# A change to a kernel

A Trainium2 kernel in raw Bass. Each change is traced through the code before it is run; then its result is given, and at the end why.

## The inputs

From the reference program:

~~~python
D_MODEL = 1024
BATCH = 1
SEQ = 256
DEPTH = 2
D_FF = 2816
N_EVEN = (DEPTH + 1) // 2
N_ODD = DEPTH // 2
N_ADA = 9
EPS = 1e-6
NEG_INF = -1e30
Q_BLOCK = 128
CONV_WIDTH = 512
CONV_GROUPS = 8
CONV_TAPS = 3
MLA_HEADS = 8
MLA_NOPE = 64
MLA_ROPE = 32
MLA_V = 64
Q_LORA = 256
KV_LORA = 128
ROPE_THETA = 10000.0
HY_IN = 3 * CONV_WIDTH + Q_LORA + KV_LORA + MLA_ROPE
HY_MIX = CONV_WIDTH + MLA_HEADS * MLA_V
NSA_HEADS = 16
NSA_KV_HEADS = 2
NSA_GROUP = NSA_HEADS // NSA_KV_HEADS
NSA_DK = 64
CMP_BLOCK = 32
CMP_STRIDE = 16
CMP_HID = 128
SLC_BLOCK = 64
N_SEL = 8
WINDOW = 512
FORCE_SCORE = 1e4
NSA_KV_W = 2 * NSA_KV_HEADS * NSA_DK
NSA_IN = NSA_HEADS * NSA_DK + 3 * NSA_KV_W + 3 * NSA_HEADS
HEAD_DIM = 64
MEM_DIM = D_MODEL // 4
MEM_HEADS = MEM_DIM // HEAD_DIM
MEM_LEN = 256
FOX_DIM = D_MODEL - MEM_DIM
FOX_HEADS = FOX_DIM // HEAD_DIM
CONV_DIM = D_MODEL - MEM_DIM
CONV_WIDTH_2 = 31
D_FF_2 = ((8 * D_MODEL // 3 + 127) // 128) * 128
N_EXPERTS = 8
TOP_K = 2
DEPTH_3 = 1
def setup_inputs(seed=0):
    out = dict(first_inputs(seed))
    for name, value in second_inputs(seed + 1).items():
        if name != "x":
            out[name + "_2"] = value
    for name, value in third_inputs(seed + 2).items():
        if name != "x":
            out[name + "_3"] = value
    return out
def setup_inputs(seed=0):
    import zlib
    import numpy as np
    out = dict(_drawn_inputs(seed))
    spreads = {}
    factors = {'hy_q_norm': 7.921,
     'hy_kv_norm': 8.0,
     'nsa_cmp_pe': 3.291,
     'nsa_gate_b': 6.179,
     'norm_mix_2': 4.004,
     'norm_mem_2': 8.0,
     'g_mq_2': 8.0,
     'g_mk_2': 8.0,
     'fox_g_q_2': 5.473,
     'fox_g_k_2': 4.301,
     'conv_b_in_2': 5.188,
     'conv_ln_g_2': 2.843,
     'conv_ln_b_2': 3.45,
     'q_norm_g_3': 5.06,
     'k_norm_g_3': 4.608,
     'norm_xattn_g_3': 6.756,
     'norm_mem_g_3': 4.302,
     'xq_norm_g_3': 7.039,
     'xk_norm_g_3': 6.845,
     'conv_b_3': 36.603,
     'norm_ffn_g_3': 3.67}
    for name, (base, spread) in spreads.items():
        noise = np.random.default_rng([zlib.crc32(name.encode()), seed]).standard_normal(out[name].shape)
        drawn = base * np.exp(spread * noise) if base else spread * noise
        out[name] = __import__('jax').numpy.asarray(drawn.astype(out[name].dtype))
    for name, factor in factors.items():
        out[name] = (out[name] * factor).astype(out[name].dtype)
    return out
~~~

## The kernel

This version passes the check below. Parts that the changes do not touch are left out, as marked.

~~~python
from contextlib import ExitStack
import numpy as np
import concourse.bass as bass
from concourse import mybir
F32 = mybir.dt.float32
F32R = mybir.dt.float32r
BF16 = mybir.dt.bfloat16
I32 = mybir.dt.int32
ACT = mybir.ActivationFunctionType
ALU = mybir.AluOpType
AX = mybir.AxisListType.X
P = 128
# ... lines 13 to 119 left out
LOADS = ("cst", "small", "x", "mem", "pos", "rot3", "pool3", "mem3")
# ... lines 121 to 145 left out
class Net:
# ... lines 147 to 200 left out
    def lay(self):
# ... lines 202 to 214 left out
        self.s_ml2, self.s_mh2 = ar.take(8, S), ar.take(8, S)
# ... lines 216 to 326 left out
class Side:
    own = None
    def __init__(self, net, e):
        self.N, self.e, self.count = net, e, net.count
# ... lines 331 to 335 left out
    def wait_ge(self, sem, what):
        v = what if isinstance(what, int) else self.count.at(sem, what)
        if self.seen.get(sem, 0) < v:
            self.e.wait_ge(self.N.sem[sem], v)
            self.seen[sem] = v
# ... lines 341 to 363 left out
        N = self.N
# ... lines 365 to 380 left out
    def network(self):
        self.start()
        self.memory()
        for l in range(2):
            for j in range(2):
                key = ("ff", l, j)
                self.need_mod(l, 7 if j else 1)
                if (key, "n") != FIRST:
# ... lines 389 to 405 left out
FIRST = (("ff", 0, 0), "n")
# ... lines 407 to 416 left out
class Pe(Side):
# ... lines 418 to 433 left out
        before = self.held.get(bank)
# ... lines 435 to 523 left out
        N = self.N
# ... lines 525 to 534 left out
        N = self.N
# ... lines 536 to 542 left out
        N = self.N
# ... lines 544 to 555 left out
        N = self.N
# ... lines 557 to 590 left out
        N = self.N
# ... lines 592 to 659 left out
        N = self.N
# ... lines 661 to 679 left out
        N = self.N
# ... lines 681 to 709 left out
    def attend(self, parts, fill=None, late={}, order=None):
        N = self.N
# ... lines 712 to 747 left out
        def values(n):
            p, i = seq[n]
            sh = p.sh
            g, gi = divmod(i, sh.group)
            b = self.take((p.key, "o", g), ob[g % 2]) if gi == 0 else self.ps((p.key, "o", g))
            self.wait_ge("dve", (p.key, "pt", i))
            p.fns["vready"](i)
            for qb in range(2):
                mine = [(kb, c * P) for c, (q, kb) in enumerate(sh.cols) if q == qb]
                o = (qb * sh.group + gi) * sh.dv
                for x, (kb, c) in enumerate(mine):
                    sz = sh.blocks[qb][kb][1]
                    t = self.mm(b[:, o:o + sh.dv], PT[0:sz, n % 2, c:c + P], p.fns["v"](i, kb), x == 0, x == len(mine) - 1)
            t.then_inc(*self.up((p.key, "o", i), ("att", "o", self.heads + n)))
        for n in range(len(seq) + 2):
            if n < len(seq):
                scores(n)
            if fill is not None:
                next(fill, None)
            if 0 <= n - 1 < len(seq):
                flip(n - 1)
            if n >= 2:
                values(n - 2)
# ... lines 771 to 785 left out
    def hybrid(self):
        N = self.N
# ... lines 788 to 800 left out
        next(u2)
        self.spread("hyq")
        self.spread("hykv")
        next(u2)
# ... lines 805 to 828 left out
        def conv_side():
# ... lines 830 to 832 left out
            next(gb2)
# ... lines 834 to 840 left out
        def keys(h):
            return [N.h_kn2[h // 2] if h % 2 else N.h_kn[:, h // 2, :], N.h_kr4[h % 4]]
# ... lines 843 to 855 left out
    def nsa(self):
        N = self.N
# ... lines 858 to 935 left out
        def rest():
# ... lines 937 to 941 left out
            next(q1)
# ... lines 943 to 951 left out
            next(q3)
# ... lines 953 to 970 left out
            yield from out(0)
            yield from out(1)
            yield
            yield
            yield from out(2)
        def q(h):
            return [N.n_q[:, h // 2, :]]
        def branch(bi, k, n):
            def ready(h):
                self.wait_ge("act", ("nsa", "q", h // 4))
                self.wait_ge("act", ("nsa", n))
            o = 128 * (bi - 1)
            return Heads(("nsa", bi), NSA, at=16 * (bi - 1), q=q, k=lambda h: [k[h % 2][:, h // 8, :]],
                         v=lambda h, kb: N.n_vv[:, kb, o + (h // 8) * 64:o + (h // 8) * 64 + 64], ready=ready,
                         vready=lambda h: self.wait_ge("act", ("nsa", "vv", 1)))
        self.base = 0
        self.attend([branch(1, (N.n_ks, N.n_ks2), "ks"), branch(2, (N.n_kw, N.n_kw2), "kw")], rest(),
                    {18: lambda: turned(0, 5), 20: lambda: turned(1, 5), 26: lambda: turned(2, 5)}, BY_GROUP)
        self.base = 4
        self.span = 4
        turned(3)
        self.need_mod(1, 5)
        yield_all(out(3))
        self.new_x()
    def pair_stat(self, key):
        sq = self.N.gs[:, self.sq % 2, :]
        self.sq += 1
        self.stat(key, [sq[:, 0:S], sq[:, S:2 * S]], self.N.C("half"))
    def pair_rows(self, key):
        self.rows_of(key, 4)
    def pair_bcast(self, key):
        for k in range(2):
            self.bcast(key, self.N.C("ex")[:, k * P:(k + 1) * P], ("bc", k), k == 1)
    def direct(self, g, q):
        l, j = divmod(g, 18)
        b = self.take(("ada", g)) if q == 0 else self.ps(("ada", g))
        i, c = self.raw([(0, "ada_w", (l,), q * 256, 2, (j * 512, 512))])
        for k in range(2):
            w = self.N.ca[:, 2 * q + k:2 * q + k + 1].to_broadcast([P, P])
            t = self.mm(b, w, c[:, k * 512:(k + 1) * 512], q == 0 and k == 0, q == 3 and k == 1)
        t.then_inc(*self.up(("raw", i), *([("ada", g)] if q == 3 else [])))
    def skipped(self, g, q):
        l, j = divmod(g, 18)
        self.raws += 1
        self.count.raws.append([(0, "ada_w", (l,), q * 256, 2, (j * 512, 512))])
    def columns(self, a, b):
        for g, q in HEAD[a:b]:
            if g in DIRECT:
                self.direct(g, q)
            else:
                self.skipped(g, q)
    def column_sums(self, g):
        N = self.N
        b = self.take(("ada", g))
        self.wait_ge("dve", ("acc", g))
        for m in range(4):
            t = self.mm(b[:, m:m + 1], self.acc[:, g % 2, m * P:(m + 1) * P], N.ones[:, 0:1], True, True)
        t.then_inc(*self.up(("ada", g)))
    def memory(self):
        N = self.N
        self.base, self.span = 0, 7
        self.adan = 4
        self.heat(13)
        self.wait_ge("act", "consts")
        self.columns(0, 8)
        self.stat("mem", [N.s_tm[:, k, :] for k in range(8)])
        self.column_sums(2)
        self.stat(FIRST, [N.T[:, k, :] for k in range(8)])
        self.columns(8, 12)
        self.wait_ge("ld_cst", 16)
        self.wait_ge("act", "tables")
        self.spread(FIRST, 7)
        halves = ((N.s_mh, N.s_ml), (N.s_mh2, N.s_ml2))
        def key(i):
            self.lin(("mem", i, "k"), [(0, "w_mem_kv_2", (i,), 0, 8, (0, 256))], ("mem", i), hh=halves[i][0], hl=halves[i][1])
        key(0)
        self.columns(12, 16)
        key(1)
        self.column_sums(1)
        self.pair_stat("mk0")
        nats = [self.nat_steps(("mem", i, "v"), [(0, "w_mem_kv_2", (i,), 0, 8, (256, 256))], ("mem", i), hh=hh, hl=hl)
                for i, (hh, hl) in enumerate(halves)]
        next(nats[0])
        self.pair_rows("mk0")
        self.pair_stat("mk1")
        next(nats[0])
        self.pair_bcast("mk0")
        self.pair_rows("mk1")
        next(nats[1])
        self.pair_bcast("mk1")
        next(nats[1])
        self.mark(("stfree", self.row["mem"]))
        self.base, self.span = 4, 4
    def mem_heads(self, i, mq, mq2, mqkey):
        N = self.N
        def ready(h):
            self.wait_ge("dve", (mqkey, "h", h // 2))
            self.wait_ge("dve", (f"mk{i}", "h", h // 2))
        return Heads(("mem", i), MEM, at=12, q=lambda h: [mq2[h // 2] if h % 2 else mq[:, h // 2, :]],
                     k=lambda h: [N.m_mk[i][:, h // 2, :]],
                     v=lambda h, kb: N.m_mv[i][:, kb, h * 64:h * 64 + 64], ready=ready,
                     vready=lambda h: self.wait_ge("act", ("mem", i, "v", 1)))
    def fox(self):
        N = self.N
        self.fence()
        name = "fox_w_in_2"
        def lin(n, i):
            base = {"q": i * 256, "k": 768 + i * 256, "mq": 2316}[n]
            return self.lin_steps(("fox", n, i), [(0, name, (0,), 0, 8, (base, 256))], "fox")
        def val(i):
            return self.nat_steps(("fox", "v", i), [(0, name, (0,), 0, 8, (1536 + i * 256, 256))], "fox")
        i, whi, wlo = self.chunk([(0, name, (0,), 0, 8, (2304, 12))])
        b = self.take(("fox", "f"))
        for k in range(8):
            self.ready("fox", k)
            w = slice(k * 12, (k + 1) * 12)
            t = self.mm3(b[0:12, 0:S], whi[:, w], wlo[:, w], N.hh[:, k, :], N.hl[:, k, :], k == 0, k == 7)
        t.then_inc(*self.up(("fox", "f")))
        self.chunk_done()
        self.final_spread()
        k0, q0 = lin("k", 0), lin("q", 0)
        next(k0)
        b = self.take(("fox", "fT"))
        self.wait_ge("act", ("fox", "f"))
        for tb in range(2):
            t = self.tr(b[:, tb * 12:(tb + 1) * 12], N.x_ncT[0:12, tb * P:(tb + 1) * P])
        t.then_inc(*self.up(("fox", "fT")))
        yield_all(k0)
        next(q0)
        b = self.take(("fox", "cs"))
        self.wait_ge("dve", ("fox", "lf"))
        self.mm(b[:, 0:12], N.C("tri_in"), N.x_lf[:, 0, :], True, True)
        self.mm(b[:, 12:24], N.ones[:, :], N.x_lf[:, 0, :], True, False)
        self.mm(b[:, 12:24], N.C("tri_in"), N.x_lf[:, 1, :], False, True).then_inc(*self.up(("fox", "cs")))
        yield_all(q0)
        b = self.take(("fox", "ncT"))
        self.wait_ge("dve", ("fox", "cs"))
        self.tr(b[0:12, 0:P], N.x_cs[:, 0, :])
        self.tr(b[0:12, P:S], N.x_cs[:, 1, :]).then_inc(*self.up(("fox", "ncT")))
        self.wide_sum("fk0", N.C("pairs"), [N.x_sq["fk0"]])
        yield_all(lin("k", 1))
        self.wide_sum("fq0", N.C("pairs"), [N.x_sq["fq0"]])
        yield_all(lin("q", 1))
        self.wide_sum("fk1", N.C("pairs"), [N.x_sq["fk1"]])
        v0 = val(0)
        next(v0)
        self.wide_sum("fq1", N.C("pairs"), [N.x_sq["fq1"]])
        next(v0)
        next(v0, None)
        def rest():
            yield from val(1)
            yield from lin("k", 2)
            q2 = lin("q", 2)
            self.wide_sum("fk2", N.C("pairs"), [N.x_sq["fk2"]])
            next(q2)
            yield
            next(q2)
            next(q2, None)
            yield
            self.wide_sum("fq2", N.C("pairs"), [N.x_sq["fq2"]])
            v2 = val(2)
            next(v2)
            yield
            next(v2)
            next(v2, None)
            yield
            yield from lin("mq", 0)
            self.mark(("fox", "in"))
            self.base, self.span = 5, 1
            self.wide_sum("fm", N.C("pairs"), [N.x_sq["fm"]])
            out0 = self.out_steps("foxout", "fox_w_out_2", "foxo", 0)
            next(out0)
            yield
            next(out0)
            next(out0, None)
# ... lines 1146 to 1149 left out
        def turned(i, bank=None):
            part = ("foxat", "nat", i) if i < 3 else (("mem", 0), "nat", 0)
# ... lines 1152 to 1168 left out
    def conv_layer(self):
        N = self.N
# ... lines 1171 to 1197 left out
        self.to_T("cvT", N.T2, 768, 2, "cvo", 6, [(("mem", 1), "nat", 0)])
# ... lines 1199 to 1221 left out
        N = self.N
# ... lines 1223 to 1253 left out
    def second(self, ex):
        N = self.N
        Sel, SelF = N.o_Sel, N.o_Sel.bitcast(F32)
        G = N.moes[:, 6, :].rearrange("p (t e) -> p t e", t=2)
# ... lines 1258 to 1308 left out
    def gather(self, ex):
        N = self.N
        Sel, SelF = N.e_Sel, N.e_Sel.bitcast(F32)
        G = N.moes[:, 6, :].rearrange("p (t e) -> p t e", t=2)
# ... lines 1313 to 1332 left out
        N = self.N
# ... lines 1334 to 1398 left out
    def moba(self):
        N = self.N
# ... lines 1401 to 1421 left out
        next(v0)
# ... lines 1423 to 1446 left out
        def rest():
# ... lines 1448 to 1450 left out
            next(v1)
# ... lines 1452 to 1485 left out
    def cross(self):
        N = self.N
# ... lines 1488 to 1517 left out
        next(q3)
        def rest():
# ... lines 1520 to 1524 left out
            next(v1)
# ... lines 1526 to 1566 left out
class Act(Side):
# ... lines 1568 to 1570 left out
    def split_to(self, i):
        N = self.N
        while self.splits <= min(i, len(self.count.specs) - 1):
            c = self.splits
            self.splits += 1
            self.wait_ge(f"land{c % RING}", 16 * (c // RING + 1))
            if c >= HB:
                self.wait_ge("mm", ("chunk", c - HB))
                self.wait_ge("lo", c - HB + 1)
            else:
                for r in range(4 * c, 4 * c + 4):
                    self.wait_ge(self.count.raw_user(r), ("raw", r))
            self.e.activation(N.whi[:, c % HB, :], N.ring[:, c % RING, :], ACT.Copy).then_inc(N.sem["hi"], 1)
            self.count.tick("hi", ())
    def chunk(self):
        self.split_to(self.chunks + HB - 1)
# ... lines 1587 to 1593 left out
        N = self.N
# ... lines 1595 to 1601 left out
        N = self.N
# ... lines 1603 to 1617 left out
    def root(self, key, div, G=1, func=ACT.Sqrt):
        N = self.N
        st = N.st[:, self.take_row(key), 0:2 * G]
        if self.row[key] >= 4:
            self.wait_ge("mm", ("stfree", self.row[key] - 4))
        self.wait_ge("mm", (key, "ss"))
        if func == ACT.Sqrt:
            self.act(st, self.ps((key, "ss"))[:, 0:2 * G], ACT.Sqrt, (key, "sqrt"), ("free", (key, "ss")),
                     scale=1.0 / div, bias=N.C("eps"))
        else:
            self.act(st, self.ps((key, "ss"))[:, 0:2 * G], func, (key, "sqrt"), ("free", (key, "ss")), scale=1.0 / div)
# ... lines 1629 to 1632 left out
    def rows_out(self, key, G):
        n = self.take_rt(key)
        self.wait_ge("mm", (key, "rows"))
        self.wait_ge("dve", "zeros")
        if n >= 2:
            self.wait_ge("mm", ("rTfree", n - 2))
        self.act(self.N.rT[n % 2][0:G, :], self.ps((key, "rows"))[0:G, 0:S], ACT.Copy, (key, "rT"), ("free", (key, "rows")))
# ... lines 1640 to 1646 left out
    def norm(self, key, X, which, n=8, ready=None, T=None):
        N = self.N
        T = N.T if T is None else T
        self.squares(key, X, n, ready or self.ready_x, T)
        self.root(key, n * P)
# ... lines 1652 to 1654 left out
        N = self.N
# ... lines 1656 to 1659 left out
        N = self.N
# ... lines 1661 to 1692 left out
        N = self.N
# ... lines 1694 to 1732 left out
        N = self.N
# ... lines 1734 to 1747 left out
    def attend(self, parts, fill=None, late={}, order=None):
        N = self.N
# ... lines 1750 to 1754 left out
        for n, (p, i) in enumerate(in_order(parts, order)):
# ... lines 1756 to 1764 left out
            if fill is not None:
                next(fill, None)
# ... lines 1767 to 1772 left out
        N = self.N
# ... lines 1774 to 1777 left out
    def hybrid(self):
        N = self.N
# ... lines 1780 to 1798 left out
        self.root("hyq", 256)
        self.root("hykv", 128)
# ... lines 1801 to 1838 left out
        N = self.N
# ... lines 1840 to 1882 left out
            yield
            lin("q", 1)
            yield
            hidden(0)
            self.chunk()
            yield
            tokens(1)
            yield
            self.chunk()
            yield
            lin("q", 2)
            yield
            self.chunk()
            yield
            lin("q", 3)
            yield
            self.raws += 5
            hidden(1)
            yield
            self.wait_ge("dve", ("nsa", "cd"))
            p = N.n_p.rearrange("p a b c -> p (a b c)")
            self.act(p, p, ACT.Exp, ("nsa", "ce"))
            yield
            yield
            self.wait_ge("mm", ("nsa", "ct"))
            self.act(N.n_pt[0:120, :], self.ps(("nsa", "ct"))[0:120, 0:512], ACT.Copy, ("nsa", "cpt"), ("free", ("nsa", "ct")))
            yield
            yield
            yield
            for _ in range(2):
                self.chunk()
                yield
                yield
                yield
            yield
            yield
            self.chunk()
        def turned(g):
            self.wait_ge("mm", ("nsa", "in"))
            self.to_T("nsaT", 2, "nsao", 2 * g)
        self.attend([Heads(("nsa", bi), NSA, at=16 * (bi - 1)) for bi in (1, 2)], rest(),
                    {18: lambda: turned(0), 20: lambda: turned(1), 26: lambda: turned(2)}, BY_GROUP)
        self.to_T("nsaT", 2, "nsao", 6)
        self.need_mod(1, 5)
        self.chunk()
        self.new_x()
    def pair_squares(self, key, x, ready, *what):
        r = self.sq
        self.sq += 1
        self.sqs.append(key)
        if r >= 2:
            self.wait_ge("mm", (self.sqs[r - 2], "ss"))
        self.wait_ge(ready, *what)
        self.act(self.N.gs[:, r % 2, :], flat2(x), ACT.Square, (key, "sq", 0), (key, "sq", 1))
    def memory(self):
        N = self.N
        self.adan = 4
        ms = N.misc[:, 34:36]
        def upper(i, hh):
            gain = N.V("norm_mem_2", i)
            for k in range(8):
                self.act(hh[:, k, :], N.s_xm[:, k, :], ACT.Copy, (("mem", i), "hi", k), scale=gain[:, k:k + 1])
        def keys(i):
            self.copy_out(("mem", i, "k"), N.m_mk[i])
            self.pair_squares(f"mk{i}", N.m_mk[i], "act", ("mem", i, "k"))
        def key_root(i):
            key = f"mk{i}"
            st = N.st[:, self.take_row(key), :]
            self.wait_ge("mm", (key, "ss"))
            ss = self.ps((key, "ss"))
            self.act(st[:, 0:4], ss[:, 0:4], ACT.Sqrt, scale=1.0 / 64, bias=ms[:, 0:1])
            self.act(st[:, 4:8], ss[:, 4:8], ACT.Sqrt, (key, "sqrt"), ("free", (key, "ss")), scale=1.0 / 64, bias=ms[:, 1:2])
        def values(i):
            self.wait_ge("dve", ("mem", "rstd"))
            self.copy_nat(("mem", i, "v"), lambda tb: N.m_mv[i][:, tb, :], scale=N.st[:, self.row["mem"], :])
        self.wait_ge("ld_mem", 16)
        upper(0, N.s_mh)
        self.squares("mem", N.s_xm, 8, lambda k: None, N.s_tm)
        self.squares(FIRST, N.X, 8, lambda k: self.wait_ge("ld_x", 16), N.T)
        self.wait_ge("ld_cst", 16)
# ... lines 1963 to 1970 stand in the diff
        self.halves(FIRST, N.T, N.hh, 8, gain_of(N, ("mod", 0, 0))[1])
        self.split_to(3)
        self.wait_ge("act", ("mem", "ms"))
        keys(0)
        self.split_to(4)
        keys(1)
        key_root(0)
        self.rows_out("mk0", 4)
        self.split_to(5)
        key_root(1)
        self.rows_out("mk1", 4)
        values(0)
        values(1)
        self.chunks += 4
    def fox(self):
        N = self.N
        f = self.fence()
        self.wait_ge("mm", f)
        self.wait_ge("dve", f)
        self.wait_ge("act", f)
        self.scale("fox", N.X, ("V", "norm_mix_2", 0))
        self.chunk()
        self.wait_ge("mm", ("fox", "f"))
        self.wait_ge("dve", ("fox", "zero"))
        self.act(N.x_ncT[0:12, :], self.ps(("fox", "f"))[0:12, 0:S], ACT.Copy, ("fox", "f"), ("free", ("fox", "f")))
        self.wait_ge("mm", ("final", "bc"))
        self.act(N.xbc[:, :], self.ps(("final", "bc"))[:, 0:S], ACT.Copy, ("final", "xb"), ("free", ("final", "bc")))
        self.chunk()
        self.wait_ge("dve", ("fox", "abs"))
        y = flat2(N.x_cs)
        self.act(y, y, ACT.Exp, scale=-1.0)
        self.wait_ge("act", self.here())
        self.act(y, y, ACT.Ln, ("fox", "ln"), bias=N.ones[:, 0:1])
        def lin(n, i):
            d = {"q": N.x_q, "k": N.x_k, "mq": N.x_mq}[n][:, 2 * i:2 * i + 2, :]
            self.copy_out(("fox", n, i), d)
            key = "fm" if n == "mq" else f"f{n}{i}"
            m = FOX_NORMS.index(key)
            if m >= 3:
                self.wait_ge("dve", (FOX_NORMS[m - 3], "h", 1))
            self.wait_ge("act", ("fox", n, i))
            self.act(N.x_sq[key], flat2(d), ACT.Square, (key, "sq", 0), (key, "sq", 1))
        def val(i, tb):
            self.wait_ge("mm", (("fox", "v", i), tb))
            self.act(N.x_vn[:, tb, i * 256:(i + 1) * 256], self.ps((("fox", "v", i), tb))[:, 0:256], ACT.Copy,
                     ("fox", "v", i, tb), ("free", (("fox", "v", i), tb)))
        lin("k", 0)
        self.chunk()
        lin("q", 0)
        self.wait_ge("mm", ("fox", "ncT"))
        self.act(N.x_ncT[0:12, :], self.ps(("fox", "ncT"))[0:12, 0:S], ACT.Copy, ("fox", "ncT"), ("free", ("fox", "ncT")),
                 scale=-1.0)
        self.wide_root("fk0", 64, N.x_sq["fk0"])
        self.chunk()
        lin("k", 1)
        self.wide_root("fq0", 64, N.x_sq["fq0"])
        self.chunk()
        lin("q", 1)
        self.wide_root("fk1", 64, N.x_sq["fk1"])
        self.chunk()
        val(0, 0)
        self.wide_root("fq1", 64, N.x_sq["fq1"])
        val(0, 1)
        def rest():
            self.chunk()
            val(1, 0)
            yield
            val(1, 1)
            yield
            self.chunk()
            yield
            lin("k", 2)
            yield
            self.chunk()
            self.wide_root("fk2", 64, N.x_sq["fk2"])
            yield
            lin("q", 2)
            yield
            self.chunk()
            self.wide_root("fq2", 64, N.x_sq["fq2"])
            val(2, 0)
            yield
            val(2, 1)
            yield
            self.chunk()
            yield
            lin("mq", 0)
            yield
            self.chunk()
            self.wide_root("fm", 64, N.x_sq["fm"])
            yield
            yield
            self.chunk()
            yield
            yield
# ... lines 2066 to 2070 left out
        self.attend([Heads("foxat", FOX), Heads(("mem", 0), MEM, at=12)], rest(),
# ... lines 2072 to 2075 left out
    def conv_layer(self):
        N = self.N
# ... lines 2078 to 2118 left out
        self.attend([Heads(("mem", 1), MEM, at=12)], rest())
        self.to_T("cvT", 2, "cvo", 6)
        self.root("mean", 768, func=ACT.Copy)
        self.wait_ge("mm", "cv_mean")
        self.squares("cvln", N.c_acc, 6, lambda k: self.wait_ge("dve", ("cv", "d", k)), N.T)
        self.root("cvln", 768)
# ... lines 2125 to 2130 left out
    def moe(self):
        N = self.N
# ... lines 2133 to 2137 left out
        self.root("moe", 1024)
# ... lines 2139 to 2149 left out
        N = self.N
# ... lines 2151 to 2196 left out
        N = self.N
# ... lines 2198 to 2234 left out
    def moba(self):
        N = self.N
# ... lines 2237 to 2258 left out
        self.root("mbk0", 64, 4)
        self.chunk()
        nat("v", 0, 0)
        self.rows_out("mbk0", 4)
        self.root("mbq0", 64, 4)
        nat("v", 0, 1)
        self.rows_out("mbq0", 4)
        self.chunk()
        lin("k", 1)
        self.root("mbk1", 64, 4)
        self.chunk()
        lin("q", 1)
        self.rows_out("mbk1", 4)
        self.root("mbq1", 64, 4)
        def rest():
            self.chunk()
            self.rows_out("mbq1", 4)
# ... lines 2276 to 2304 left out
    def cross(self):
        N = self.N
# ... lines 2307 to 2324 left out
        self.root("x3", 1024)
# ... lines 2326 to 2375 left out
class Dve(Side):
# ... lines 2377 to 2392 left out
    def split_to(self, i):
        N = self.N
        while self.splits <= min(i, len(self.count.specs) - 1):
            c = self.splits
            self.splits += 1
            self.wait_ge("hi", c + 1)
            if c < HB:
                for r in range(4 * c, 4 * c + 4):
                    self.wait_ge(self.count.raw_user(r), ("raw", r))
            self.e.tensor_tensor(N.wlo[:, c % HB, :], N.ring[:, c % RING, :], N.whi[:, c % HB, :].bitcast(F32),
                                 ALU.subtract).then_inc(N.sem["lo"], 1)
            self.count.tick("lo", ())
    def chunk(self):
        self.split_to(self.chunks + HB - 1)
# ... lines 2407 to 2413 left out
    def rinv(self, key, G=1):
        st = self.N.st[:, self.take_row(key), 0:2 * G]
        self.wait_ge("act", (key, "sqrt"))
        self.rec(st, st, (key, "rstd"))
    def lower(self, key, T, hl, hh, tiles, shift=None):
        for k in tiles:
            self.wait_ge("act", (key, "hi", k))
            if shift is None:
                self.tt(hl[:, k, :], T[:, k, :], hh[:, k, :].bitcast(F32), ALU.subtract, (key, "h", k))
            else:
                self.stt(hl[:, k, :], T[:, k, :], shift[:, k:k + 1], hh[:, k, :].bitcast(F32), ALU.add, ALU.subtract,
                         (key, "h", k))
# ... lines 2426 to 2431 left out
    def norm(self, key, X, which, n=8):
        self.rinv(key)
        self.scale(key, X, which, n)
    def scale(self, key, X, which, n=8, gain=None):
        N = self.N
# ... lines 2437 to 2441 left out
        for k in range(n + 2):
# ... lines 2443 to 2445 left out
            if k >= 2:
                self.lower(key, N.T, N.hl, N.hh, (k - 2,), shift)
    def final_norm(self):
        N = self.N
# ... lines 2450 to 2454 left out
        N = self.N
# ... lines 2456 to 2463 left out
        N = self.N
# ... lines 2465 to 2478 left out
        N = self.N
# ... lines 2480 to 2507 left out
        N = self.N
# ... lines 2509 to 2516 left out
        N = self.N
# ... lines 2518 to 2530 left out
        N = self.N
# ... lines 2532 to 2583 left out
        N = self.N
# ... lines 2585 to 2597 left out
    def attend(self, parts, fill=None, late={}, order=None):
        N = self.N
# ... lines 2600 to 2620 left out
        def values(n):
            p, i = seq[n]
            g, gi = divmod(i, p.sh.group)
            if gi < p.sh.group - 1:
                return
            h = slice(p.at + g * p.sh.group, p.at + (g + 1) * p.sh.group)
            s_, r_ = [N.att[:, k, h, :].rearrange("p a b -> p (a b)") for k in (1, 2)]
            self.wait_ge("act", (p.key, "p", i))
            self.ts(r_, s_, 1e-20, None, ALU.max, None)
            self.wait_ge("dve", self.here())
            self.rec(r_, r_)
            self.wait_ge("dve", self.here())
            self.wait_ge("mm", (p.key, "o", i))
            p.fns["done"](g, self.ps((p.key, "o", g)), N.att[:, 2, h, :], (p.key, "nat", g), ("free", (p.key, "o", g)))
        for n in range(len(seq) + 2):
            if n < len(seq):
                scores(n)
            if fill is not None:
                next(fill, None)
            if 0 <= n - 1 < len(seq):
                flip(n - 1)
            if n >= 2:
                values(n - 2)
# ... lines 2644 to 2649 left out
        N = self.N
# ... lines 2651 to 2658 left out
        N = self.N
# ... lines 2660 to 2665 left out
    def hybrid(self):
        N = self.N
# ... lines 2668 to 2719 left out
        self.rinv("hyq")
        self.rinv("hykv")
# ... lines 2722 to 2725 left out
        self.lower("hyqn", T4[:, 2:4, :], N.hql, N.hqh, range(2))
        self.wait_ge("act", ("hy", "cos"))
        self.lower("hykvn", N.T[:, 1:2, :], N.hkl, N.hkh, range(1))
# ... lines 2729 to 2788 left out
        N = self.N
# ... lines 2790 to 2905 left out
            yield
            for _ in range(2):
                self.chunk()
                yield
                yield
                yield
            yield
            yield
            self.chunk()
        def gated(bi):
            def put(g, O, ri, *keys):
                cf = N.misc[:, 8:16].rearrange("p (a b) -> p a b", a=4)
                gg = N.n_gt[:, :, :].rearrange("p t (h c) -> p h t c", c=3)[:, g * 4:g * 4 + 4, :, bi]
                self.wait_ge("dve", ("nsa", "rate"))
                self.tt(cf, ri, gg, ALU.mult)
                self.wait_ge("dve", self.here())
                if bi == 1 and g < 2:
                    self.put_nat(0, 64, 4)(g, O, cf, *keys)
                    return
                if bi == 1:
                    self.wait_ge("dve", ("nsa", "sums"))
                for qb in range(2):
                    i = O[:, qb * 256:(qb + 1) * 256].rearrange("p (g d) -> p g d", g=4)
                    d = N.n_tmp[:, qb * 256:(qb + 1) * 256]
                    self.tt(d.rearrange("p (g d) -> p g d", g=4), i, cf[:, :, qb:qb + 1].to_broadcast([P, 4, 64]), ALU.mult)
                    self.wait_ge("dve", self.here())
                    n = N.T2[:, qb, g * 256:(g + 1) * 256]
                    self.tt(n, n, d, ALU.add, *(keys if qb else ()))
            return put
        def turned(g):
            if g == 0:
                block_sums()
            self.wait_ge("mm", ("nsa", "in"))
            self.to_T("nsaT", 2, "nsao", 2 * g)
        self.attend([Heads(("nsa", bi), NSA, at=16 * (bi - 1), done=gated(bi)) for bi in (1, 2)], rest(),
                    {18: lambda: turned(0), 20: lambda: turned(1), 26: lambda: turned(2)}, BY_GROUP)
        self.to_T("nsaT", 2, "nsao", 6)
        self.need_mod(1, 5)
        self.chunk()
        self.finish("nsaout", (1, 5))
    def wide_inv(self, key, out):
        self.wait_ge("act", (key, "sqrt"))
        self.rec(out, out, (key, "inv"))
    def halved(self, key, x, x2, gain, inv):
        self.wait_ge("dve", (key, "inv"))
        for k in range(2):
            b = inv[:, k * S:(k + 1) * S]
            self.stt(x2[k], x[:, k, :], gain[:, 1:2], b, ALU.mult, ALU.mult)
            self.wait_ge("dve", self.here())
            self.stt(x[:, k, :], x[:, k, :], gain[:, 0:1], b, ALU.mult, ALU.mult, (key, "h", k))
    def scaled_pair(self, key, x, gain, inv):
        self.wait_ge("dve", (key, "inv"))
        for k in range(2):
            self.stt(x[:, k, :], x[:, k, :], gain, inv[:, k * S:(k + 1) * S], ALU.mult, ALU.mult, (key, "h", k))
    def half_gain(self, col, k, s=1.0):
        o = self.N.misc[:, k:k + 2]
        self.ts(o, self.N.C("half"), col, s, ALU.mult, ALU.mult)
        return o
    def pair(self, key, x, gain):
        for k in range(2):
            bc = (key, ("bc", k))
            self.wait_ge("mm", bc)
            self.stt(x[:, k, :], x[:, k, :], gain, self.ps(bc)[:, 0:S], ALU.mult, ALU.mult, (key, "h", k), ("free", bc))
    def memory(self):
        N = self.N
        self.adan = 4
        def lower(i, hh, hl):
            gain = N.V("norm_mem_2", i)
            for k in range(8):
                self.wait_ge("act", (("mem", i), "hi", k))
                self.stt(hl[:, k, :], N.s_xm[:, k, :], gain[:, k:k + 1], hh[:, k, :].bitcast(F32), ALU.mult, ALU.subtract,
                         (("mem", i), "h", k))
        def columns(part):
            for g, q in HEAD[4 * part:4 * part + 4]:
                if g in DIRECT:
                    self.raws += 1
                else:
                    self.ada_quarter(g, q)
        columns(0)
        self.wait_ge("ld_mem", 16)
# ... lines 2986 to 2995 stand in the diff
        self.wait_ge("ld_x", 16)
        self.wait_ge("dve", ("part", 0, 1))
        self.wait_ge("mm", (FIRST, "bc"))
        b, gain, shift = self.ps((FIRST, "bc"))[:, 0:S], *gain_of(N, ("mod", 0, 0))
# ... lines 3000 to 3010 stand in the diff
        self.pair("mk0", N.m_mk[0], N.V("g_mk_2", 0))
        self.split_to(5)
        self.rinv("mk1", 4)
        self.pair("mk1", N.m_mk[1], N.V("g_mk_2", 1))
        self.chunks += 4
    def scaled(self, col, k, s):
        o = self.N.misc[:, k:k + 1]
        self.ts(o, col, s, None, ALU.mult, None)
        return o
    def fox(self):
        N = self.N
        f = self.fence()
        self.wait_ge("mm", f)
        self.wait_ge("act", f)
        self.wait_ge("dve", f)
        self.scale("fox", N.X, None, gain=N.g12)
        st = N.st[:, self.row["final"] % 4, 2:4]
        self.wait_ge("act", ("final", "sqrt0"))
        self.rec(st, st, ("final", "rstd0"))
        gq = self.scaled(N.V("fox_g_q_2", 0), 20, 0.125)
        self.e.memset(N.x_ncT, 0.0).then_inc(*self.up(("fox", "zero")))
        gm = self.half_gain(N.V("g_mq_2", 0), 44, 0.125)
        gk = self.half_gain(N.V("fox_g_k_2", 0), 46)
        def keys(i):
            t = slice(2 * i, 2 * i + 2)
            self.halved(f"fk{i}", N.x_k[:, t, :], [N.x_k2[:, 2 * i + j, :] for j in range(2)], gk, N.x_sq[f"fk{i}"])
        self.wait_ge("dve", self.here())
        self.chunk()
        x, y = flat2(N.x_lf), flat2(N.x_cs)
        self.chunk()
        self.wait_ge("mm", ("fox", "fT"))
        for tb in range(2):
            self.tt(N.x_lf[:, tb, :], self.ps(("fox", "fT"))[:, tb * 12:(tb + 1) * 12], N.V("fox_b_f_2", 0), ALU.add)
        self.mark(("free", ("fox", "fT")))
        self.wait_ge("dve", self.here())
        self.stt(y, x, -1.0, x, ALU.mult, ALU.max, ("fox", "abs"))
        self.wait_ge("act", ("fox", "ln"))
        self.wait_ge("dve", self.here())
        self.ts(x, x, 0.0, None, ALU.min, None)
        self.wait_ge("dve", self.here())
        self.tt(x, x, y, ALU.subtract, ("fox", "lf"))
        self.chunk()
        self.wait_ge("mm", ("fox", "cs"))
        self.cp(y, self.ps(("fox", "cs"))[:, 0:24], ("fox", "cs"), ("free", ("fox", "cs")))
        self.wide_inv("fk0", N.x_sq["fk0"])
        self.chunk()
        self.wide_inv("fq0", N.x_sq["fq0"])
        self.chunk()
        keys(0)
        self.wide_inv("fk1", N.x_sq["fk1"])
        self.chunk()
        self.scaled_pair("fq0", N.x_q[:, 0:2, :], gq, N.x_sq["fq0"])
        self.wide_inv("fq1", N.x_sq["fq1"])
        keys(1)
        def rest():
            self.chunk()
            self.scaled_pair("fq1", N.x_q[:, 2:4, :], gq, N.x_sq["fq1"])
            yield
            yield
            self.chunk()
            yield
            self.final_scale((0,))
            yield
            self.chunk()
            self.wide_inv("fk2", N.x_sq["fk2"])
            self.final_scale((1,))
            yield
            self.final_scale((2,))
            yield
            self.chunk()
            keys(2)
            self.wide_inv("fq2", N.x_sq["fq2"])
            self.final_scale((3,))
            yield
            self.scaled_pair("fq2", N.x_q[:, 4:6, :], gq, N.x_sq["fq2"])
            self.final_scale((4,))
            yield
            self.chunk()
            self.final_scale((5,))
            yield
            self.final_scale((6,))
            yield
            self.chunk()
            self.wide_inv("fm", N.x_sq["fm"])
            self.final_scale((7,))
            yield
# ... lines 3097 to 3106 left out
        self.attend([Heads("foxat", FOX, done=self.put_nat(0, 64, 4)),
                     Heads(("mem", 0), MEM, at=12, done=self.put_nat(768, 64, 4))], rest(),
# ... lines 3109 to 3112 left out
    def conv_layer(self):
        N = self.N
# ... lines 3115 to 3138 left out
        def run(n):
            for _ in range(n):
                next(taps, None)
# ... lines 3142 to 3170 left out
        self.attend([Heads(("mem", 1), MEM, at=12, done=self.put_nat(768, 64, 4))], rest())
# ... lines 3172 to 3180 left out
        self.rinv("cvln")
# ... lines 3182 to 3193 left out
    def moe(self):
        N = self.N
# ... lines 3196 to 3199 left out
        self.rinv("moe")
# ... lines 3201 to 3230 left out
        def lower(k):
            key = ("moe", "zT", k)
            hi, lo = [a[:, :, k * P:(k + 2) * P] for a in (N.hh2, N.hl2)]
            self.wait_ge("act", key)
            self.tt(lo, self.ps(key).rearrange("p (t a) -> p t a", t=2), hi.bitcast(F32), ALU.subtract, ("free", key))
        lower(0)
        lower(2)
# ... lines 3238 to 3246 left out
        lower(4)
        self.wait_ge("dve", self.here())
        self.rec(ga, ga)
        lower(6)
# ... lines 3251 to 3263 left out
        N = self.N
# ... lines 3265 to 3273 left out
        N = self.N
# ... lines 3275 to 3312 left out
        N = self.N
# ... lines 3314 to 3357 left out
    def moba(self):
        N = self.N
# ... lines 3360 to 3392 left out
        self.rinv("mbk0", 4)
        self.chunk()
        self.rinv("mbq0", 4)
# ... lines 3396 to 3400 left out
        self.rinv("mbk1", 4)
        self.chunk()
        rope("q", 0)
        self.rinv("mbq1", 4)
# ... lines 3405 to 3438 left out
    def cross(self):
        N = self.N
# ... lines 3441 to 3456 left out
        self.rinv("x3")
# ... lines 3458 to 3463 left out
        self.lower("x3", N.T, N.a_xl, N.a_xh, range(8))
# ... lines 3465 to 3503 left out
class Pool(Side):
    own = "pool"
    def start(self):
        N = self.N
        self.load("small", N.sm[:, :], N.dram["small"])
        self.raw_to(4)
        self.load("mem", N.s_xm, N.dram["mem2"])
# ... lines 3511 to 3524 left out
        N = self.N
# ... lines 3526 to 3561 left out
        N = self.N
# ... lines 3563 to 3576 left out
        N = self.N
# ... lines 3578 to 3584 left out
        N = self.N
# ... lines 3586 to 3590 left out
        N = self.N
# ... lines 3592 to 3598 left out
        N = self.N
# ... lines 3600 to 3695 left out
~~~

## The check

Each version is built for the chip and then run in the instruction-level simulator with its race detector on. The run must end, and the outputs must be finite and agree with the reference within bounds. A version can fail by a data race, a semaphore race, a deadlock, NaN or inf, wrong values, a read of memory that it has not written, or a refusal by the build. The simulator fills memory that was never written with NaN and refuses most reads of bytes that still belong to an earlier tile. The race detector takes semaphore waits and drains, with what follows from them, as order. Queue order serves between TensorE's matmuls and transposes, except in the row-tile case below; on another engine it does not order a compute instruction's write after an earlier compute instruction's read, whatever the distance. It also counts as data races, when nothing orders them, two engines on one PSUM bank and 32-partition quadrant, reads included; two matmuls from different row tiles of one tiling mode into one bank and quadrant; and two Pool instructions in which different Q7 cores both read or both write the same 16 partitions, the cores being counted from each operand's start partition. A wait on an engine's compute instruction covers its earlier compute instructions. Most reads of SBUF or PSUM bytes last written under another tensor's name are refused, padding included.

## Change 1, to the kernel above

~~~diff
--- before.py
+++ after.py
@@ -1963,8 +1963,9 @@
         self.wait_ge("mm", ("mem", "ss"))
         self.act(ms, self.ps(("mem", "ss"))[:, 0:2], ACT.Identity, ("mem", "ms"), scale=EPS / 1024, bias=N.C("eps2"))
         self.root("mem", 1024)
+        self.split_to(0)
+        self.root(FIRST, 1024)
         upper(1, N.s_mh2)
-        self.root(FIRST, 1024)
         self.tables()
         self.split_to(1)
         self.wait_ge("dve", ("part", 0, 0))
@@ -2986,10 +2987,13 @@
         lower(0, N.s_mh, N.s_ml)
         columns(1)
         self.rinv("mem")
-        lower(1, N.s_mh2, N.s_ml2)
         self.rinv(FIRST)
         self.split_to(0)
         columns(2)
+        lower(1, N.s_mh2, N.s_ml2)
+        self.split_to(1)
+        columns(3)
+        self.split_to(2)
         self.wait_ge("ld_cst", 16)
         self.ada_sums(2)
         self.ada_sums(3)
@@ -3000,11 +3004,9 @@
         for k in range(8):
             self.stt(N.T[:, k, :], N.X[:, k, :], gain[:, k:k + 1], b, ALU.mult, ALU.mult, (FIRST, "n", k),
                      *([("free", (FIRST, "bc"))] if k == 7 else []))
-        columns(3)
-        self.split_to(1)
         self.ada_sums(0)
         self.ada_sums(1)
-        self.split_to(2)
+        self.split_to(3)
         self.lower(FIRST, N.T, N.hl, N.hh, range(8), shift)
         self.split_to(4)
         self.rinv("mk0", 4)
~~~

### Trace

1. The diff, hunk by hunk.
 - Act `memory`: `split_to(0)` (writes `whi[:,0]`, +1 on `hi`) and `root(FIRST, 1024)` now come before `upper(1, N.s_mh2)`. `tables()`, `split_to(1)` and the wait on `("part", 0, 0)` stay.
 - Dve `memory`, first part: `lower(1, ...)` moves behind `rinv(FIRST)`, `split_to(0)` and `columns(2)`. `split_to(1)`, `columns(3)` and `split_to(2)` now come before `ada_sums(2)` (`wlo` slots 1 and 2, semaphore `lo`, accumulators of the last HEAD quarters).
 - Dve `memory`, second part: `columns(3)`, `split_to(1)` and `split_to(2)` leave their old places; `split_to(3)` stands before `lower(FIRST, ...)`.

2. Act `split_to(0)`. For c=0 it waits `land0` >= 16 and, if 0 < HB, the users of raws 0..3, then writes `whi[:,0]` and raises `hi` to 1. Can those raw users depend on something Act does later? Dve `columns(0)` is its first work in `memory`, and Pe's `columns(0, 8)` stands before both `stat` calls. The only printed Act wait ahead of Pe's columns is `consts`. Nothing printed makes them depend on `root(FIRST)`, so this closes as far as the lines show; the definition of `raw_user` is left out.

3. Act `root(FIRST)` before `upper(1)`. It waits `mm (FIRST, "ss")`. Pe issues `stat(FIRST, ...)` after `stat("mem")` and `column_sums(2)`, which waits `dve ("acc", 2)`. Neither printed Pe step needs `(("mem", 1), "hi", k)`. On Dve, `rinv(FIRST)` waits Act's `sqrt`, which no longer sits behind `upper(1)`. Would accumulator 2 need a quarter in `columns(2)` or `columns(3)`? `HEAD` is left out, but the passing order already has `rinv(FIRST)` before `columns(2)` on Dve, and Pe must complete the statistics for that. The new order leaves that pair alone.

4. Dve `lower(1, N.s_mh2, N.s_ml2)`, now after `columns(2)`. It waits `act (("mem", 1), "hi", k)`, k=0..7, from `upper(1)`. Act reaches `upper(1)` after split 0 and the FIRST root, both free of `lower(1)`. Its consumer is Pe `key(1)`, which comes later. Closed.

5. Dve `split_to(1)`. The loop has `splits`=1, so c=1 waits `hi` >= 2. Act reaches its own `split_to(1)` after `tables()`, without first meeting the `("part", 0, 0)` wait. Its count there is `hi` = 2. Raws 4..7 come from Dve `columns(1)` or Pe `columns(0, 8)`, both earlier. This wait can be met.

6. Dve `split_to(2)`. Now `splits`=2, and c=2 executes `self.wait_ge("hi", c + 1)`, that is `hi` >= 3. Which Act line supplies the third increment? The Act order is:
 - `split_to(0)`: `hi` = 1
 - root FIRST, `upper(1)`, `tables()`
 - `split_to(1)`: `hi` = 2
 - `wait_ge("dve", ("part", 0, 0))`
 - `halves(FIRST, N.T, N.hh, 8, ...)`
 - `split_to(3)`: c=2 gives 3, c=3 gives 4.
 The third increment therefore stands behind both the part wait and the halves.

7. Can Act pass those while Dve is held at `hi` >= 3? `halves` takes `N.T` scaled, and `(FIRST, "n", k)` is signalled by the Dve `stt` loop, which stands after `split_to(2)`, after `ada_sums(2)`, `ada_sums(3)` and the wait on `(FIRST, "bc")`. The body of `halves` is left out, so its exact wait is not seen. The part wait precedes it. The calls that combine the modulation part `("part", 0, 0)` are `ada_sums(0)` and `ada_sums(1)`, which Dve has after the loop; their body is also left out, yet every `ada_sums` call comes after the new `split_to(2)`. Dve's earlier calls are only `columns`, `lower`, `rinv` and splits.

8. Check against the old order: Dve ran the `stt` loop, `columns(3)`, `split_to(1)`, `ada_sums(0)`, `ada_sums(1)`, and only then `split_to(2)`. Act then had its parts and normalised tiles, finished `halves`, and reached `hi` = 3. The moved split reverses this. The cycle is Dve `hi` >= 3 -> Act `split_to(3)` -> Act part wait and `halves` -> Dve `ada_sums(0/1)` and `(FIRST, "n")` -> behind Dve `split_to(2)`.

9. Remaining places. `columns(3)` before `ada_sums(2)` might reuse an `acc[:, g % 2]` slot early; `HEAD` and `ada_quarter` are left out, so that remains open. `split_to(3)` before `lower(FIRST)` waits `hi` >= 4; Act reaches that after `halves`, which needs no `lower(FIRST)` in the printed lines. Raws 12..15 include Pe `columns(12, 16)`, behind `key(0)`, whose chunk 0 is already split. This one alone would be harmless.

10. Weighing: the cycle in steps 6 to 8 does not depend on timing, since both queues issue in order and only Act raises `hi` in the printed lines. It arises early in `memory`, before any output. The accumulator question is only possible. The forecast is that Dve waits for `hi` = 3 and Act for Dve's part for ever.

Verdict before the run: it deadlocks (chance of passing: 3 in 100).

### Result

The version deadlocked.

~~~text
DeadlockException: Deadlock detected!
simulate(): machine quiescent with 48 timeline(s) still parked — deadlock:
  core 0 I-24122: parked on SemWait { wait: SyncWait { sync_type: semaphore, id: 102, ant_name: Some("s_dve"), wait_mode: sem_ge_imm, wait_value: Some(54), wait_reg: None }, receive_overhead_ns: 8 }
  core 0 I-264: parked on SemWait { wait: SyncWait { sync_type: semaphore, id: 102, ant_name: Some("s_dve"), wait_mode: sem_ge_imm, wait_value: Some(39), wait_reg: None }, receive_overhead_ns: 29 }
[cut]
~~~

## Trying a fix

Steps 6 to 8 found it. The printed waits on `s_dve` for 54 and 39 fit Dve parked at `hi` >= 3; their engines are unnamed and the rest is cut. Chunk 2 must follow `ada_sums(1)` on Dve, where the existing `split_to(3)` covers it.

~~~diff
--- before.py
+++ after.py
@@ -2994,5 +2994,4 @@
         self.split_to(1)
         columns(3)
-        self.split_to(2)
         self.wait_ge("ld_cst", 16)
         self.ada_sums(2)
~~~

Dve now reaches the `stt` loop and both late `ada_sums` calls without needing `hi` = 3. Act can then finish `halves` and raise `hi` to 4, which `split_to(3)` awaits; its raws 12 to 15 need Pe `columns(12, 16)`, which precedes `key(1)`. Left-out accumulator slots and bank reuse could still hide a fault from the early `columns(3)`, but two accumulated groups of different parity make that unlikely. Chance of passing: 85 in 100.

The patched version passed the check.

The run confirms that taking the early `split_to(2)` out of Dve ends the deadlock; the patched version was not run on a chip. The patch cures the fault and gives up the early low half of chunk 2. "Chunk 2 must follow `ada_sums(1)`" is too strong: an Act `split_to(2)` before the part wait is another place. The "two accumulated groups of different parity" are 2 and 1, as Pe's printed `column_sums(2)` and `column_sums(1)` show; which quarters feed them stands in the left-out `HEAD` and `DIRECT`.

## Why change 1 failed

The rule, that a wait whose increment sits behind the waiter can never be met, comes from the code. The original kernel also had Dve wait for the third `hi`, but only after the normalising loop and both late sums had been issued, so Act could get past its part wait and `halves`. A chip would hang too (not run): the Trainium skill page on debugging hangs names unsatisfiable semaphore waits as a usual cause.

The trace in hindsight. The forecast was right. Step 6 decided it by counting `hi` to 2 and finding the third increment behind the part wait; steps 7 and 8 closed the cycle. Step 7 rested on the left-out bodies of `halves` and `ada_sums`, and said so; all `ada_sums` calls follow the stalled split, so the cycle needs only that the part comes from one of them. Steps 2 and 3 leaned on the left-out `raw_user` and `HEAD`. The accumulator doubt in step 9 is settled for the simulator: the patched version keeps `columns(3)` before `ada_sums(2)` and passes.

To carry over. When a split that waits on another engine's counter is moved earlier, count that engine's increments up to its next blocking wait, and check that what this wait needs is not issued behind the moved split.
